# A change to a kernel

A Trainium2 kernel in Tile. Each change is traced through the code before it is run; then its result is given, and at the end why.

## The inputs

From the reference program:

~~~python
D_MODEL = 1024
BATCH = 1
SEQ = 1024
DEPTH = 1
ATTN_W = D_MODEL // 2
N_ATTN_HEADS = 8
HEAD_DIM = ATTN_W // N_ATTN_HEADS
POOL_W = D_MODEL - ATTN_W
POOL_WINDOWS = (2, 4, 8, 16)
POOL_C = POOL_W // len(POOL_WINDOWS)
IN_COLS = 3 * ATTN_W + N_ATTN_HEADS + POOL_W
D_FF = 2816
CONV_W = 3
Q_BLOCK = 128
EPS = 1e-6
kernel_name = "hybrid_fox_pool_convffn_adaln"
_drawn_inputs = setup_inputs
def setup_inputs(seed: int = 0) -> dict:
    key = jax.random.key(seed)
    ks = jax.random.split(key, 18)
    f32 = jnp.float32
    nrm = lambda k, shape, s: jax.random.normal(k, shape, f32) * s
    return {
        "x": nrm(ks[0], (BATCH, SEQ, D_MODEL), 1.0),
        "c": nrm(ks[1], (BATCH, D_MODEL), 1.0),
        "mod_w": nrm(ks[2], (DEPTH, D_MODEL, 6 * D_MODEL), 0.5 * D_MODEL ** -0.5),
        "mod_b": nrm(ks[3], (DEPTH, 6 * D_MODEL), 0.02),
        "norm1_g": 1.0 + nrm(ks[4], (DEPTH, D_MODEL), 0.02),
        "norm2_g": 1.0 + nrm(ks[5], (DEPTH, D_MODEL), 0.02),
        "w_in": nrm(ks[6], (DEPTH, D_MODEL, IN_COLS), D_MODEL ** -0.5),
        "b_f": jax.random.uniform(ks[7], (DEPTH, N_ATTN_HEADS), f32, 1.0, 6.0),
        "pool_w": nrm(ks[8], (DEPTH, len(POOL_WINDOWS), POOL_C, POOL_C), POOL_C ** -0.5),
        "pool_scale": 1.0 + nrm(ks[9], (DEPTH, POOL_W), 0.1),
        "w_out": nrm(ks[10], (DEPTH, ATTN_W + POOL_W, D_MODEL), (ATTN_W + POOL_W) ** -0.5),
        "ffn_up": nrm(ks[11], (DEPTH, D_MODEL, 2 * D_FF), D_MODEL ** -0.5),
        "ffn_conv_w": nrm(ks[12], (DEPTH, CONV_W, 2 * D_FF), CONV_W ** -0.5),
        "ffn_conv_b": nrm(ks[13], (DEPTH, 2 * D_FF), 0.02),
        "ffn_down": nrm(ks[14], (DEPTH, D_FF, D_MODEL), D_FF ** -0.5),
        "final_g": 1.0 + nrm(ks[15], (D_MODEL,), 0.02),
    }
def setup_inputs(seed=0):
    import zlib
    import numpy as np
    out = dict(_drawn_inputs(seed))
    spreads = {}
    factors = {'norm1_g': 8.0, 'norm2_g': 8.0, 'pool_scale': 3.004, 'ffn_conv_b': 8.0, 'final_g': 2.855}
    for name, (base, spread) in spreads.items():
        noise = np.random.default_rng([zlib.crc32(name.encode()), seed]).standard_normal(out[name].shape)
        drawn = base * np.exp(spread * noise) if base else spread * noise
        out[name] = __import__('jax').numpy.asarray(drawn.astype(out[name].dtype))
    for name, factor in factors.items():
        out[name] = (out[name] * factor).astype(out[name].dtype)
    return out
~~~

## The kernel

This version passes the check below. Parts that the changes do not touch are left out, as marked.

~~~python
from contextlib import ExitStack
import concourse.bass as bass
import concourse.tile as tile
from concourse import mybir
from concourse.masks import make_identity
from concourse._compat import with_exitstack
F32 = mybir.dt.float32
R = mybir.dt.float32r
BF16 = mybir.dt.bfloat16
AF = mybir.ActivationFunctionType
ALU = mybir.AluOpType
S = 1024
D = 1024
NH = 8
DH = 64
AW = 512
DFF = 2816
NF = DFF // 128
KT = D // 128
TT = S // 128
# ... lines 21 to 33 stand in the diff
    tc: tile.TileContext,
    x, c, mod_w, mod_b, norm1_g, norm2_g, w_in, b_f, pool_w, pool_scale,
    w_out, ffn_up, ffn_conv_w, ffn_conv_b, ffn_down, final_g, out,
):
    nc = tc.nc
    x = x[0]
    out = out[0]
    mod_w, mod_b, w_in, w_out = mod_w[0], mod_b[0], w_in[0], w_out[0]
    ffn_up, ffn_conv_w, ffn_conv_b, ffn_down = ffn_up[0], ffn_conv_w[0], ffn_conv_b[0], ffn_down[0]
    norm1_g, norm2_g, pool_w, pool_scale, b_f = norm1_g[0], norm2_g[0], pool_w[0], pool_scale[0], b_f[0]
    cp = ctx.enter_context(tc.tile_pool(name="cp", bufs=1))
    sb = ctx.enter_context(tc.tile_pool(name="sb", bufs=1))
# ... lines 46 to 49 left out
        return sb.tile(shape, dt, tag=tag, name=name, bufs=bufs)
    def Tv(name, shape=(128, 1024), dt=R):
        return T("v", list(shape), dt, name, 8)
    def Tqk(name, shape=(128, 1024), dt=R):
        return T("qk", list(shape), dt, name, 9)
    def Tp(name, shape=(128, 1024), dt=F32):
        return T("p", list(shape), dt, name, 5)
    def Tpt(name, shape=(128, 512), dt=R):
        return T("pt", list(shape), dt, name, 4)
    def Tfb(name):
        return T("fb", [128, 1024], F32, name, 2)
    def Tmx(name, shape=(128, 1024), dt=F32):
        return T("mx", list(shape), dt, name, 8)
    def Twr(name, shape=(128, 512), dt=F32):
        return T("wr", list(shape), dt, name, 3)
    def Tw(name, shape=(128, 512)):
        return T("w", list(shape), R, name, 6)
    def Ts(name, w, dt=F32):
        return T("sm", [128, 8], dt, name, 16)[:, 0:w]
    def S2(name):
        return ps["b"].tile([128, 1024], F32, tag="s2", name=name, bufs=2)
    def B1(name):
        if "b" in ps:
            return ps["b"].tile([128, 512], F32, tag="b1", name=name, bufs=4)
        return ps["a"].tile([128, 512], F32, tag="a1", name=name, bufs=8)
    def f(ap):
        return ap.bitcast(F32)
    mm = nc.tensor.matmul
# ... lines 78 to 90 left out
    ET = mybir.EngineType
    order = ExitStack()
    order.enter_context(tc.manual_schedule(engines={ET.PE}))
    startup = ExitStack()
    startup.enter_context(tc.manual_schedule(engines={ET.DVE, ET.Activation, ET.Pool}))
    loads = ExitStack()
    loads.enter_context(tc.manual_schedule(engines={ET.SP}))
# ... lines 98 to 101 left out
    HIb = sb.tile([128, KT, S], R, tag="hi", name="HIb", bufs=1)
    LOb = sb.tile([128, KT, S], R, tag="lo", name="LOb", bufs=1)
    HI = [HIb[:, k, :] for k in range(KT)]
    LO = [LOb[:, k, :] for k in range(KT)]
    xt = {}
    def load_x(t):
        xt[t] = Tmx(f"x{t}")
        nc.sync.dma_start(out=xt[t], in_=x[t * 128:(t + 1) * 128, :])
    UCOL = 3 * AW + NH
    su_cols = [0, AW, UCOL + 384]
    su_raw = {}
    su_w = [(Tv(f"suh{i}", (128, KT, 128)), Tv(f"sul{i}", (128, KT, 128))) for i in range(3)]
    def su_load(i, hf):
        raw = su_raw[i, hf] = Twr(f"sur{i}", (128, 4, 128))
        nc.sync.dma_start(out=raw, in_=w_in[hf * 512:(hf + 1) * 512, su_cols[i]:su_cols[i] + 128]
                          .rearrange("(k p) c -> p k c", p=128))
    def su_split(i, hf, eng):
        raw = su_raw[i, hf]
        h, l = su_w[i]
        h, l = h[:, hf * 4:hf * 4 + 4, :], l[:, hf * 4:hf * 4 + 4, :]
        nc.scalar.copy(out=h, in_=raw)
        eng.tensor_sub(out=l, in0=raw, in1=f(h))
    modv = mod_w.rearrange("(k p) (g j b) -> g j p k b", p=128, g=6, b=128)
    mst = {}
    def load_mod_d(j):
        st = []
        for hf in range(2):
            m = (Tqk if j < 4 else Tmx)("mst", (128, 4, 2, 128), F32)
            for g in range(2):
                nc.sync.dma_start(out=m[:, :, g, :], in_=modv[g, j][:, hf * 4:hf * 4 + 4, :])
            st.append(m)
        mst[j] = st
    wv_raw = {}
    wf_raw = cp.tile([128, KT, 8], F32, name="wf_raw")
    def load_wv(vh):
        r = []
        for hf in range(2):
            m = Tp("wvr", (128, 4, 256))
            nc.sync.dma_start(out=m, in_=w_in[hf * 512:(hf + 1) * 512, 2 * AW + vh * 256:2 * AW + vh * 256 + 256]
                              .rearrange("(k p) c -> p k c", p=128))
            r.append(m)
# ... lines 143 to 150 left out
    def warm(n):
        w = B1("warm")
        for _ in range(n):
            mm(w[:, 0:128], lhsT=identb, rhs=identb, start=True, stop=True)
    warm(WARM[0])
    colA = cp.tile([128, 64], F32, name="colA")
    pa = B1("pa")
# ... lines 158 to 164 left out
    ce = Ts("ce", 8)
    nc.scalar.activation(out=ce, in_=c_col, func=AF.Exp, scale=-1.0)
# ... lines 167 to 170 left out
    nc.vector.scalar_tensor_tensor(out=nb, in0=nb, scalar=1.0, in1=n1_col, op0=ALU.add, op1=ALU.mult)
    def rstd_a(ss, name, w=1):
        a = Ts(name + "a", w)
        y = Ts(name + "y", w)
        nc.vector.tensor_scalar(out=a, in0=ss, scalar1=1.0 / D, scalar2=EPS, op0=ALU.mult, op1=ALU.add)
        nc.scalar.activation(out=y, in_=a, func=AF.Sqrt)
        return a, y
    def rstd_b(a, y, name, w=1):
        t = Ts(name + "t", w)
        nc.vector.reciprocal(out=y, in_=y)
        nc.vector.tensor_mul(out=t, in0=y, in1=y)
        nc.vector.scalar_tensor_tensor(out=t, in0=t, scalar=-0.5, in1=a, op0=ALU.mult, op1=ALU.mult)
        nc.vector.scalar_tensor_tensor(out=y, in0=t, scalar=1.5, in1=y, op0=ALU.add, op1=ALU.mult)
# ... lines 184 to 188 left out
    def norm_sq(t):
        if t % 2 == 0:
            sst[t // 2] = Ts("ss", 2)
        junk = Tfb("junk")
        nc.scalar.activation(out=junk, in_=xt[t], func=AF.Square, accum_out=sst[t // 2][:, t % 2:t % 2 + 1])
    def norm_scale(t):
        a, y = rs[t // 2]
        rstd_b(a, y, "n1", 2)
        nc.vector.tensor_scalar(out=xt[t], in0=xt[t], scalar1=y[:, 0:1], scalar2=None, op0=ALU.mult)
        nc.gpsimd.tensor_scalar(out=xt[t + 1], in0=xt[t + 1], scalar1=y[:, 1:2], scalar2=1.0,
                                op0=ALU.mult, op1=ALU.mult)
    def norm_T(t, gs=range(4)):
        for g in gs:
            tp = nps[t, g] = B1("tp")
# ... lines 203 to 206 left out
    def norm_evac(t, g):
        for j in (2 * g, 2 * g + 1):
            if j not in xT:
                xT[j] = (Tp if j < 5 else Tv if j < 7 else Tqk)(f"xT{j}", (128, 1024), F32)
# ... lines 211 to 219 left out
    def mod_pe(j):
        pm = pms[j] = B1("pm")
        for g in range(2):
            for k in range(NV, KT):
                mm(pm[:, 0:2], lhsT=mst[j][1][:, k % 4, g, :], rhs=cact[:, k, 1 - g:3 - g],
                   start=g == 0 and k == NV, stop=False)
    def mod_dve(j, k0=0, k1=KT):
        if k0 == 0:
            accs[j] = Ts2("accd")
        acc = accs[j]
        for k in range(k0, k1):
            m = mst[j][k // 4][:, k % 4]
            if k == 0:
                nc.vector.tensor_scalar(out=acc, in0=m, scalar1=cact[:, 0, 1:2], scalar2=None, op0=ALU.mult)
            else:
                nc.vector.scalar_tensor_tensor(out=acc, in0=m, scalar=cact[:, k, 1:2], in1=acc,
                                               op0=ALU.mult, op1=ALU.add)
    def mod_end(j):
        fresh = j not in pms
        pm = B1("pm") if fresh else pms[j]
        for g in range(2):
            mm(pm[:, 0:2], lhsT=accs[j][:, g, :], rhs=one_z[:, 1 - g:3 - g], start=fresh and g == 0, stop=g == 1)
        nc.scalar.activation(out=A1[:, j:j + 1], in_=pm[:, 1:2], func=AF.Identity, scale=n1_col[:, j:j + 1],
                             bias=nb[:, j:j + 1])
        nc.scalar.activation(out=H1[:, j:j + 1], in_=pm[:, 0:1], func=AF.Identity, bias=mb_col[:, j:j + 1])
    def Ts2(name):
        return Tpt(name, (128, 2, 128), F32)
    def make_hT(j, ch, eng):
        sl = slice(ch * 512, (ch + 1) * 512)
        raw = xT[j][:, sl]
        t = (Tpt if j < 5 else Twr if ch == 0 else Tmx)("hf", (128, 512), F32)
        nc.scalar.activation(out=HI[j][:, sl], in_=raw, func=AF.Identity, scale=A1[:, j:j + 1], bias=H1[:, j:j + 1])
        nc.scalar.activation(out=t, in_=raw, func=AF.Identity, scale=A1[:, j:j + 1], bias=H1[:, j:j + 1])
        eng.tensor_sub(out=LO[j][:, sl], in0=t, in1=f(HI[j][:, sl]))
    def su_mm(j, ch, parts=(0, 1, 2)):
        if j == 0 and 0 in parts:
            su_ps.update({(i, ch): B1(f"psu{i}{ch}") for i in range(3)})
        for n in parts:
            w, act = ((0, HI), (0, LO), (1, HI))[n]
            for i in range(3):
                mm(su_ps[i, ch], lhsT=su_w[i][w][:, j, :], rhs=act[j][:, ch * 512:(ch + 1) * 512],
                   start=j == 0 and n == 0, stop=j == KT - 1 and n == 2)
    su_ps = {}
    su_dst = [lambda ch, i=i: su_ps[i, ch] for i in range(3)]
    dm = Ts("dm", 1)
    nc.scalar.activation(out=dm, in_=ones[:, 0:1], func=AF.Sqrt)
    def wv_gen(vh, r):
        n, g = (264, 3) if vh == 0 else (256, 4)
        mk = Tqk if vh == 0 else Tmx
        for k0 in range(0, KT, g):
            k1 = min(k0 + g, KT)
            h, l = mk("wvh", (128, g, n), R), mk("wvl", (128, g, n), R)
            for a in range(k0, k1):
                r.append((h[:, a - k0, :], l[:, a - k0, :]))
            a = k0
            while a < k1:
                b = min(k1, (a // 4 + 1) * 4)
                raw = wv_raw[vh][a // 4][:, a % 4:a % 4 + b - a, :]
                hh, ll = h[:, a - k0:b - k0, 0:256], l[:, a - k0:b - k0, 0:256]
                nc.scalar.copy(out=hh, in_=raw)
                nc.gpsimd.tensor_sub(out=ll, in0=raw, in1=f(hh))
                a = b
            if vh == 0:
                rf = wf_raw[:, k0:k1, :]
                hh, ll = h[:, 0:k1 - k0, 256:264], l[:, 0:k1 - k0, 256:264]
                nc.scalar.copy(out=hh, in_=rf)
                nc.vector.tensor_sub(out=ll, in0=rf, in1=f(hh))
            yield
    def make_wv(vh):
        r = []
        for _ in wv_gen(vh, r):
            pass
        return r
    rs = {}
    def norm_pair(t):
        rs[t // 2] = rstd_a(sst[t // 2], "n1", 2)
# ... lines 296 to 346 left out
    for j in range(4, KT):
        load_mod_d(j)
    load_wv(0)
    nc.sync.dma_start(out=wf_raw, in_=w_in[:, 3 * AW:3 * AW + 8].rearrange("(k p) c -> p k c", p=128))
    w0 = []
    w0g = wv_gen(0, w0)
    for j in range(KT):
        if j > 0:
            su_mm(j, 0, (0,))
        if j + 1 < KT:
            mod_end(j + 1)
            if j + 2 < KT:
# ... lines 359 to 361 left out
        if j + 1 < KT:
# ... lines 363 to 365 left out
        for i in {1: (0, 1), 2: (2,)}.get(j, ()):
            su_split(i, 1, nc.gpsimd)
        if j == 6:
            next(w0g, 0)
        su_mm(j, 1)
    next(w0g, 0)
# ... lines 372 to 381 left out
    pb = B1("pb")
    nc.tensor.transpose(pb[:, 0:100], rowsB[0:100, :], ident[0:100, 0:100])
    nc.tensor.transpose(pb[:, 100:188], rowsC[0:88, :], ident[0:88, 0:88])
    nc.vector.tensor_copy(out=colB, in_=pb[:, 0:188])
    n2_col, psc_col, cb_col = colB[:, 0:8], colB[:, 8:12], colB[:, 12:56]
    cw_col = [colB[:, 56 + 44 * w:56 + 44 * (w + 1)] for w in range(3)]
    bfb = cp.tile([128, NH], F32, name="bfb")
    nc.sync.dma_start(out=bfb, in_=b_f.partition_broadcast(128))
    invc = cp.tile([128, 16], F32, name="invc")
    for i in range(16):
# ... lines 392 to 437 stand in the diff
        elif g == 4:
            nc.vector.scalar_tensor_tensor(out=A2, in0=pmc, scalar=1.0, in1=mb_col[:, 32:40],
                                           op0=ALU.add, op1=ALU.add)
            nc.vector.tensor_mul(out=A2, in0=A2, in1=n2_col)
        else:
            col = Ts("gcol", 8)
            nc.vector.tensor_add(out=col, in0=pmc, in1=mb_col[:, 8 * g:8 * g + 8])
            yield
# ... lines 446 to 451 stand in the diff
    def wsplit(src, c0, hf):
        raw = Twr("wraw", (128, 4, 128))
        nc.sync.dma_start(out=raw, in_=src[hf * 512:(hf + 1) * 512, c0:c0 + 128].rearrange("(k p) c -> p k c", p=128))
        h, l = Tw("wh", (128, 4, 128)), Tw("wl", (128, 4, 128))
        nc.scalar.copy(out=h, in_=raw)
        nc.gpsimd.tensor_sub(out=l, in0=raw, in1=f(h))
        return h, l
    def unit_gen(src, c0, name, res):
        t = [B1(name), B1(name)]
        yield from unit_steps(src, c0, lambda ch: t[ch])
        res(lambda ch: t[ch])
        yield
    def unit_steps(src, c0, dst):
        for hf in range(2):
            h, l = wsplit(src, c0, hf)
            for k in range(4):
                kk = hf * 4 + k
                for ch in range(2):
                    for w, act, p0, p1 in ((h, HI, True, False), (h, LO, False, False), (l, HI, False, True)):
                        mm(dst(ch), lhsT=w[:, k, :], rhs=act[kk][:, ch * 512:(ch + 1) * 512],
                           start=kk == 0 and p0, stop=kk == KT - 1 and p1)
                        if (kk, ch) != (KT - 1, 1) or not p1:
                            yield
    def unit(src, c0, name):
        s = S2(name)
# ... lines 477 to 521 stand in the diff
        n = 264 if vh == 0 else 256
        for t in range(TT):
            if t % 4 == 0:
                for p in (2 * vh, 2 * vh + 1):
                    vt[p, t // 4] = Tv(f"vt{p}", (128, 4, 2, 128))
            pv = B1("psv")
            for k in range(KT):
                h, l = w[k]
                ts_ = slice(t * 128, (t + 1) * 128)
                mm(pv[:, 0:n], lhsT=HI[k][:, ts_], rhs=h, start=k == 0, stop=False)
                mm(pv[:, 0:n], lhsT=HI[k][:, ts_], rhs=l, start=False, stop=False)
                mm(pv[:, 0:n], lhsT=LO[k][:, ts_], rhs=h, start=False, stop=k == KT - 1)
            for i, p in enumerate((2 * vh, 2 * vh + 1)):
                v = vt[p, t // 4]
                src = pv[:, i * 128:(i + 1) * 128].rearrange("p (a b) -> p a b", b=64)
                nc.scalar.copy(out=v[:, t % 4, :, 0:64], in_=src)
                nc.vector.tensor_sub(out=v[:, t % 4, :, 64:128], in0=src, in1=f(v[:, t % 4, :, 0:64]))
            if vh == 0:
                nc.vector.tensor_add(out=fl[:, t, :], in0=pv[:, 256:264], in1=bfb)
            yield
    def chain(*gens):
        for g in gens:
            yield from g
    def take(gen, n):
        for _ in range(n):
            if next(gen, 1) == 1:
                return
    modg = chain(*(mod_vec_gen(g) for g in (2, 3, 4, 5)))
# ... lines 550 to 565 stand in the diff
    nc.vector.scalar_tensor_tensor(out=e_, in0=fl, scalar=-1.0, in1=fl, op0=ALU.mult, op1=ALU.min)
    nc.scalar.activation(out=e_, in_=e_, func=AF.Exp)
    nc.vector.tensor_scalar_add(u_, e_, 1.0)
    nc.scalar.activation(out=l_, in_=u_, func=AF.Ln)
    nc.vector.scalar_tensor_tensor(out=e_, in0=u_, scalar=-1.0, in1=e_, op0=ALU.add, op1=ALU.subtract)
    nc.vector.reciprocal(out=u_, in_=u_)
    nc.vector.tensor_mul(out=e_, in0=e_, in1=u_)
    nc.vector.tensor_sub(out=l_, in0=l_, in1=e_)
    for _ in range(3):
        take(v1, 1)
        take(modg, 1)
    lf = cp.tile([128, TT, NH], F32, name="lf")
    nc.vector.scalar_tensor_tensor(out=lf, in0=fl, scalar=0.0, in1=l_, op0=ALU.min, op1=ALU.subtract)
    pf = B1("pf")
    lf2 = lf.rearrange("p a b -> p (a b)")
    mm(pf[:, 0:64], lhsT=tri, rhs=lf2, start=True, stop=True)
    mm(pf[:, 64:128], lhsT=ones, rhs=lf2, start=True, stop=True)
    Fc = cp.tile([128, TT, NH], F32, name="Fc")
    run_ = Tpt("frun", (128, TT, NH), F32)
    nc.vector.tensor_copy(out=run_, in_=pf[:, 64:128].rearrange("p (a b) -> p a b", b=NH))
    for t in range(1, TT - 1):
        nc.vector.tensor_add(out=run_[:, t, :], in0=run_[:, t, :], in1=run_[:, t - 1, :])
    nc.vector.tensor_copy(out=Fc[:, 0, :], in_=pf[:, 0:8])
    nc.vector.tensor_add(out=Fc[:, 1:8, :], in0=pf[:, 8:64].rearrange("p (a b) -> p a b", b=NH), in1=run_[:, 0:7, :])
# ... lines 590 to 596 stand in the diff
    nc.vector.tensor_copy(out=FT, in_=pft[0:64, 0:128])
    fd = dr.tile([TT, NH, 128], F32, name="fd")
    nc.sync.dma_start(out=fd.rearrange("a b c -> (a b) c"), in_=FT)
    class Item:
        def __init__(self, h, ch):
            self.h, self.ch = h, ch
            self.p, self.hb = h // 2, h % 2
        def begin(self):
            h, p, ch = self.h, self.p, self.ch
            self.P = []
            if ch == 0:
                if self.hb == 0:
                    mixed[p] = Tmx(f"mix{p}")
                Fb = Tfb("Fb")
                nc.sync.dma_start(out=Fb.rearrange("p (a b) -> p a b", b=128),
                                  in_=fd[:, h, :].partition_broadcast(128))
# ... lines 613 to 619 stand in the diff
            pt = Tp("P")
            mns = []
            for n0 in range(0, L, 512):
                n1 = min(n0 + 512, L)
# ... lines 624 to 630 stand in the diff
                nc.vector.tensor_tensor_reduce(out=pt[:, n0:n1], in0=s[:, 0:n], in1=Fb[:, n0:n1], scale=1.0,
                                               scalar=3.0e38, op0=ALU.add, op1=ALU.min, accum_out=mn)
                mns.append(mn)
# ... lines 634 to 645 stand in the diff
            for kb in range(2):
                k0 = (2 * kp + kb) * 128
                if diag and kb == 1:
                    nc.tensor.transpose(tp[:, 256:384], P[1][:, k0:k0 + 128], ident)
                else:
                    for i in range(2):
                        o = kb * 256 + i * 128
                        nc.tensor.transpose(tp[:, o:o + 128], P[i][:, k0:k0 + 128], ident)
            W = 384 if diag else 512
            ph, pl = Tpt("ph"), Tpt("pl")
            nc.scalar.copy(out=ph[:, 0:W], in_=tp[:, 0:W])
            nc.vector.tensor_sub(out=pl[:, 0:W], in0=tp[:, 0:W], in1=f(ph[:, 0:W]))
            return ph, pl
        def values(self, kp, pp, lo):
            x_ = pp[lo]
            diag = kp == self.ch
            cc = self.ch % 2
            if cc == 0 and kp == 0 and not lo:
                pvs[self.h, self.ch // 2] = B1("pv")
            pv = pvs[self.h, self.ch // 2]
            for kb in range(2):
                b = 2 * kp + kb
                V = vt[self.p, b // 4][:, b % 4, self.hb, :]
                if diag and kb == 1:
                    o = pv[:, cc * 256 + 128:cc * 256 + 256]
                    sl = slice(256, 384)
                else:
# ... lines 673 to 723 stand in the diff
        po = pos[dh, t] = B1("po")
        for n, k in enumerate(KORD):
            h, l = wo[dh, k]
            mm(po, lhsT=HI[k][:, ts_], rhs=h, start=n == 0, stop=False)
            yield
            mm(po, lhsT=HI[k][:, ts_], rhs=l, start=False, stop=False)
            yield
            mm(po, lhsT=LO[k][:, ts_], rhs=h, start=False, stop=n == KT - 1)
            yield
    wog = [wo_gen(0, t) for t in range(4)]
    def wo_fill():
        for m in (15, 3, 3):
            for g in wog:
                for _ in range(m):
# ... lines 738 to 757 stand in the diff
            def fill(w):
                nonlocal q, npos
                m = min(q, -(-q * w // npos))
                take(src, m)
# ... lines 762 to 793 stand in the diff
    hns = {}
    def wo_finish(dh, t):
        ds_ = slice(dh * 512, (dh + 1) * 512)
        if dh == 0:
            x1.append(Tqk(f"x1{t}", (128, 1024), F32))
            nc.sync.dma_start(out=x1[t], in_=x[t * 128:(t + 1) * 128, :])
        tmp = Tpt("ot", (128, 512), F32)
        nc.vector.tensor_mul(out=tmp, in0=pos[dh, t], in1=g1b[:, ds_])
        nc.vector.tensor_add(out=x1[t][:, ds_], in0=x1[t][:, ds_], in1=tmp)
        if dh == 1:
            xn = Tp("xn")
            ss = Ts("ss2", 1)
            nc.scalar.activation(out=xn, in_=x1[t], func=AF.Square, accum_out=ss)
            y = rstd_of(ss, "n2")
            nc.vector.tensor_scalar(out=xn, in0=x1[t], scalar1=y, scalar2=None, op0=ALU.mult)
            hns[t] = xn
    def make_h2T(t):
        ts_ = slice(t * 128, (t + 1) * 128)
        xn = hns[t]
        hn = Tp("hn")
        for g in range(2):
            tp = B1("tp2")
# ... lines 816 to 818 left out
            for q in range(4):
                j = g * 4 + q
                o, i_ = hn[:, j * 128:(j + 1) * 128], tp[:, q * 128:(q + 1) * 128]
                if g == 0:
                    nc.scalar.activation(out=o, in_=i_, func=AF.Identity, scale=A2[:, j:j + 1], bias=H2[:, j:j + 1])
                else:
                    nc.vector.tensor_scalar(out=o, in0=i_, scalar1=A2[:, j:j + 1], scalar2=H2[:, j:j + 1],
                                            op0=ALU.mult, op1=ALU.add)
        hv = hn.rearrange("p (a b) -> p a b", b=128)
        nc.scalar.copy(out=HIb[:, :, ts_], in_=hv)
        eng = nc.gpsimd if t < 6 else nc.vector
        eng.tensor_sub(out=LOb[:, :, ts_], in0=hv, in1=f(HIb[:, :, ts_]))
    for t in range(4):
        take(wog[t], 3)
        wo_finish(0, t)
    take(wo_gen(0, 4), 99)
    wo_finish(0, 4)
    load_wo(1, 0, Tmx)
    ps_ctx.close()
    ps["b"] = ctx.enter_context(tc.tile_pool(name="psb", bufs=1, space=bass.MemoryType.PSUM))
    for t in range(5, TT):
        take(wo_gen(0, t), 99)
        wo_finish(0, t)
        load_wo(1, t - 4, Tmx if t < 7 else Tv)
    for t in range(TT):
        take(wo_gen(1, t), 99)
# ... lines 845 to 851 left out
    def conv(s, jj, name):
        t = Tp(name)
        nc.scalar.activation(out=t, in_=s, func=AF.Identity, scale=cw_col[2][:, jj:jj + 1], bias=cb_col[:, jj:jj + 1])
        for sh, w in ((1, 1), (2, 0)):
            nc.vector.scalar_tensor_tensor(out=t[:, sh:S], in0=s[:, 0:S - sh], scalar=cw_col[w][:, jj:jj + 1],
                                           in1=t[:, sh:S], op0=ALU.mult, op1=ALU.add)
        return t
    act = {}
    def up(j):
# ... lines 861 to 871 left out
        ah, al = Tmx("ah", dt=R), Tmx("al", dt=R)
        nc.scalar.copy(out=ah, in_=tv)
        nc.vector.tensor_sub(out=al, in0=tv, in1=f(ah))
        act[j] = (ah, al)
    def up_first():
        s = [S2("sg"), S2("sv")]
        w = []
        for g in range(2):
            h, l = Tv("w0h", (128, KT, 128)), Tv("w0l", (128, KT, 128))
            for hf in range(2):
                raw = Twr("wraw", (128, 4, 128))
                nc.sync.dma_start(out=raw, in_=ffn_up[hf * 512:(hf + 1) * 512, g * DFF:g * DFF + 128]
                                  .rearrange("(k p) c -> p k c", p=128))
                ks = slice(hf * 4, hf * 4 + 4)
                nc.scalar.copy(out=h[:, ks, :], in_=raw)
                nc.gpsimd.tensor_sub(out=l[:, ks, :], in0=raw, in1=f(h[:, ks, :]))
            w.append((h, l))
        for ch in range(2):
            sl = slice(ch * 512, (ch + 1) * 512)
            for g in range(2):
                h, l = w[g]
                for k in range(KT):
                    for ww, a_, first, last in ((h, HI, True, False), (h, LO, False, False), (l, HI, False, True)):
                        mm(s[g][:, sl], lhsT=ww[:, k, :], rhs=a_[k][:, sl],
                           start=k == 0 and first, stop=k == KT - 1 and last)
# ... lines 897 to 900 left out
    def load_wd(j):
        h, l = Tv("wdh"), Tv("wdl")
        for dh in range(2):
            ds_ = slice(dh * 512, (dh + 1) * 512)
            raw = Twr("wdr")
            nc.sync.dma_start(out=raw, in_=ffn_down[j * 128:(j + 1) * 128, ds_])
            nc.gpsimd.tensor_mul(out=raw, in0=raw, in1=g2b[:, ds_])
            nc.scalar.copy(out=h[:, ds_], in_=raw)
            nc.gpsimd.tensor_sub(out=l[:, ds_], in0=raw, in1=f(h[:, ds_]))
        wd[j] = (h, l)
    fin = {}
    def down(js, tiles, last=False):
        for t in tiles:
            ts_ = slice(t * 128, (t + 1) * 128)
            for dh in range(2):
                ds_ = slice(dh * 512, (dh + 1) * 512)
                pd = B1("pd")
                for n, j in enumerate(js):
                    ah, al = act[j]
                    h, l = wd[j]
                    mm(pd, lhsT=ah[:, ts_], rhs=h[:, ds_], start=n == 0, stop=False)
                    mm(pd, lhsT=ah[:, ts_], rhs=l[:, ds_], start=False, stop=False)
                    mm(pd, lhsT=al[:, ts_], rhs=h[:, ds_], start=False, stop=n == len(js) - 1)
                nc.vector.tensor_add(out=x1[t][:, ds_], in0=x1[t][:, ds_], in1=pd)
                if last:
                    if dh == 0:
                        o = Tp("ofin")
                        ss = Ts("ss3", 2)
                        fin[t] = (o, ss)
                    nc.scalar.activation(out=o[:, ds_], in_=x1[t][:, ds_], func=AF.Square,
                                         accum_out=ss[:, dh:dh + 1])
            if last and t > 0:
                finish(t - 1)
    def finish(t):
        o, ss = fin[t]
        st = Ts("st3", 1)
        nc.vector.tensor_add(out=st, in0=ss[:, 0:1], in1=ss[:, 1:2])
        y = rstd_of(st, "n3")
        for dh in range(2):
            ds_ = slice(dh * 512, (dh + 1) * 512)
            nc.vector.scalar_tensor_tensor(out=o[:, ds_], in0=x1[t][:, ds_], scalar=y, in1=fgb[:, ds_],
                                           op0=ALU.mult, op1=ALU.mult)
            nc.sync.dma_start(out=out[t * 128:(t + 1) * 128, ds_], in_=o[:, ds_])
    G = 2
    groups = [list(range(a, a + G)) for a in range(0, NF, G)]
    for n, js in enumerate(groups):
# ... lines 947 to 955 left out
    finish(TT - 1)
_INS = ['x', 'c', 'mod_w', 'mod_b', 'norm1_g', 'norm2_g', 'w_in', 'b_f', 'pool_w', 'pool_scale', 'w_out',
        'ffn_up', 'ffn_conv_w', 'ffn_conv_b', 'ffn_down', 'final_g']
_OUTS = [((1, S, D), 'float32')]
def kernel(**inputs):
# ... lines 961 to 963 left out
    from concourse import mybir as _mybir
    from concourse.bass_utils import run_bass_kernel_spmd as _run
    nc = _bacc.Bacc("TRN2", target_bir_lowering=False, num_devices=1, dynamic_dma_scratch_size=1024)
    arrays, args = {}, []
    for name in _INS:
        a = _np.ascontiguousarray(inputs[name])
        arrays[f"in_{name}_dram"] = a
        args.append(nc.dram_tensor(f"in_{name}_dram", a.shape, _mybir.dt.from_np(a.dtype), kind="ExternalInput").ap())
    for i, (shape, dtype) in enumerate(_OUTS):
        dt = _mybir.dt.from_np(_np.dtype(dtype))
        args.append(nc.dram_tensor(f"out_{i}_dram", shape, dt, kind="ExternalOutput").ap())
# ... lines 975 to 979 left out
~~~

## The check

Each version is built for the chip and then run in the instruction-level simulator with its race detector on. The run must end, and the outputs must be finite and agree with the reference within bounds. A version can fail by a data race, a semaphore race, a deadlock, NaN or inf, wrong values, a read of memory that it has not written, or a refusal by the build. The simulator fills memory that was never written with NaN and refuses most reads of bytes that still belong to an earlier tile. Tile gives a tile its slot at its first write; tiles of one tag take their slots in the order in which the code first writes them, while other ready work may be reordered; a deadlock over slots is found when the kernel is built.

## Change 1, to the kernel above

~~~diff
--- before.py
+++ after.py
@@ -21,13 +21,16 @@
 EPS = 1e-6
 BIG = 1e30
 WINS = (2, 4, 8, 16)
-QUOTA = [3 * q for q in [5, 6, 7, 9, 5] + [3, 5, 6, 2, 3, 5, 6, 2] * 2 + [5, 7, 9, 5, 6, 7, 9] + [5, 6, 8, 9]]
+ZORD = ('q1', 'k1', 'q2', 'k2', 'u2', 'q3', 'k3', 'u1', 'u0')
+NB = (1, 1)
+ENG = {mybir.EngineType.DVE, mybir.EngineType.Activation}
+QUOTA = [3 * q for q in [5, 6, 7, 9, 5] + [4, 6, 7, 3] * 4 + [5, 6, 8, 3, 4, 6] + [7, 3, 5, 6, 7]]
 WARM = (16, 80, 15, 15, 10)
 NV = 6
 LOJ = 7
 SPLIT_AT = 27
-WO_AT = 28
-WOL = {22: 0, 24: 1, 26: 2, 27: 3}
+WO_AT = 27
+WOL = {22: 0, 24: 1, 25: 2, 26: 3}
 @with_exitstack
 def kernel_body(
     ctx: ExitStack,
@@ -392,46 +395,62 @@
         nc.gpsimd.memset(invc[:, i:i + 1], 1.0 / (i + 1))
     mixed = {}
     qk = {}
-    def evac_q(p, psq):
+    def evac_q_gen(p, psq):
         qs = [Tqk(f"qa{p}"), Tqk(f"qb{p}")]
+        lo = Tqk(f"ql{p}")
         for ch in range(2):
             sl = slice(ch * 512, (ch + 1) * 512)
-            for q, a, b in ((qs[0], 0, 64), (qs[1], 64, 0)):
-                src = psq(ch)[a:a + 64, :]
-                nc.scalar.activation(out=q[a:a + 64, sl], in_=src, func=AF.Copy, scale=-0.125)
-                nc.vector.scalar_tensor_tensor(out=q[b:b + 64, sl], in0=src, scalar=-0.125,
-                                               in1=f(q[a:a + 64, sl]), op0=ALU.mult, op1=ALU.subtract)
-        qk[p] = qs
-    def evac_k(p, psk):
-        r = [Tqk(f"k{n}{p}") for n in range(4)]
+            nc.scalar.activation(out=qs[0][:, sl], in_=psq(ch), func=AF.Copy, scale=-0.125)
+        yield
         for ch in range(2):
             sl = slice(ch * 512, (ch + 1) * 512)
-            for i, (a, b) in enumerate(((0, 64), (64, 0))):
-                kh, kl = r[2 * i], r[2 * i + 1]
-                src = psk(ch)[a:a + 64, :]
-                nc.scalar.copy(out=kh[a:a + 64, sl], in_=src)
-                nc.vector.tensor_sub(out=kl[a:a + 64, sl], in0=src, in1=f(kh[a:a + 64, sl]))
-        for i, (a, b) in enumerate(((0, 64), (64, 0))):
-            for kk in r[2 * i:2 * i + 2]:
-                nc.sync.dma_start(out=f(kk[b:b + 64, :]), in_=f(kk[a:a + 64, :]))
-        qk[p] += r
+            nc.vector.scalar_tensor_tensor(out=lo[:, sl], in0=psq(ch), scalar=-0.125, in1=f(qs[0][:, sl]),
+                                           op0=ALU.mult, op1=ALU.subtract)
+        nc.sync.dma_start(out=f(qs[1][64:128, :]), in_=f(qs[0][64:128, :]))
+        nc.sync.dma_start(out=f(qs[1][0:64, :]), in_=f(lo[64:128, :]))
+        nc.sync.dma_start(out=f(qs[0][64:128, :]), in_=f(lo[0:64, :]))
+        qk[p] = qs
+        yield
+    def evac_k_gen(p, psk):
+        k0, k1, kl = [Tqk(f"k{n}{p}") for n in range(3)]
+        for ch in range(2):
+            sl = slice(ch * 512, (ch + 1) * 512)
+            nc.scalar.copy(out=k0[:, sl], in_=psk(ch))
+        yield
+        for ch in range(2):
+            sl = slice(ch * 512, (ch + 1) * 512)
+            nc.vector.tensor_sub(out=kl[:, sl], in0=psk(ch), in1=f(k0[:, sl]))
+        nc.sync.dma_start(out=f(k1[64:128, :]), in_=f(k0[64:128, :]))
+        nc.sync.dma_start(out=f(k1[0:64, :]), in_=f(k0[64:128, :]))
+        nc.sync.dma_start(out=f(k0[64:128, :]), in_=f(k0[0:64, :]))
+        qk[p] += [k0, k1, kl]
+        yield
     md = dr.tile([2, D], F32, name="md")
     A2 = cp.tile([128, 8], F32, name="A2")
     H2 = cp.tile([128, 8], F32, name="H2")
     def mod_vec_gen(g):
         acc = Tmx("macc")
+        rows = []
         for k in range(KT):
-            m = Tmx("mrow")
-            nc.sync.dma_start(out=m, in_=mod_w[k * 128:(k + 1) * 128, g * D:(g + 1) * D])
+            while len(rows) < min(k + 2, KT):
+                m = Tmx("mrow")
+                r = len(rows) * 128
+                nc.sync.dma_start(out=m, in_=mod_w[r:r + 128, g * D:(g + 1) * D])
+                rows.append(m)
+            if k == 0:
+                yield
+            m = rows[k]
             if k == 0:
                 nc.vector.tensor_scalar(out=acc, in0=m, scalar1=cact[:, 0, 1:2], scalar2=None, op0=ALU.mult)
             else:
                 nc.vector.scalar_tensor_tensor(out=acc, in0=m, scalar=cact[:, k, 1:2], in1=acc,
                                                op0=ALU.mult, op1=ALU.add)
             yield
+        yield
         pm = B1("pmv")
         for j in range(KT):
             mm(pm[:, 2 * j:2 * j + 2], lhsT=acc[:, j * 128:(j + 1) * 128], rhs=ones[:, 0:2], start=True, stop=True)
+        yield
         pmc = pm[:, 0:16].rearrange("p (j two) -> p j two", two=2)[:, :, 0]
         if g == 3:
             nc.vector.tensor_add(out=H2, in0=pmc, in1=mb_col[:, 24:32])
@@ -446,6 +465,7 @@
             pg = B1("pg")
             nc.tensor.transpose(pg[0:8, 0:128], col, ident)
             gr = Tpt("gr", (8, 128), F32)
+            yield
             nc.vector.tensor_copy(out=gr, in_=pg[0:8, 0:128])
             nc.sync.dma_start(out=md[0 if g == 2 else 1, :].rearrange("(a b) -> a b", b=128), in_=gr)
         yield
@@ -477,45 +497,49 @@
         for _ in unit_steps(src, c0, lambda ch: s[:, ch * 512:(ch + 1) * 512]):
             pass
         return s
-    def pool_group(g, us, mk):
+    def pool_gen(g, us):
         w = WINS[g]
         u = Tmx(f"mix{4 + g}")
+        mixed[4 + g] = u
         for ch in range(2):
             nc.scalar.copy(out=u[:, ch * 512:(ch + 1) * 512], in_=us(ch))
+        yield
         cur = u
         sh = 1
         while sh < w:
-            nx = mk("pw", dt=F32)
+            nx = Tqk("pw", dt=F32)
             nc.gpsimd.tensor_add(out=nx[:, sh:S], in0=cur[:, sh:S], in1=cur[:, 0:S - sh])
-            nc.vector.tensor_copy(out=nx[:, 0:sh], in_=cur[:, 0:sh])
+            nc.gpsimd.tensor_copy(out=nx[:, 0:sh], in_=cur[:, 0:sh])
             cur = nx
             sh *= 2
-        nc.vector.tensor_mul(out=cur[:, 0:w - 1], in0=cur[:, 0:w - 1], in1=invc[:, 0:w - 1])
-        nc.vector.tensor_sub(out=cur[:, 0:w - 1], in0=cur[:, 0:w - 1], in1=u[:, 0:w - 1])
+            yield
+        raw = Twr("pwr", (128, 128))
+        nc.sync.dma_start(out=raw, in_=pool_w[g])
+        yield
+        whl = Twr("pwh", (128, 256), R)
+        wh, wl = whl[:, 0:128], whl[:, 128:256]
+        nc.scalar.copy(out=wh, in_=raw)
+        nc.gpsimd.tensor_sub(out=wl, in0=raw, in1=f(wh))
+        nc.gpsimd.tensor_mul(out=cur[:, 0:w - 1], in0=cur[:, 0:w - 1], in1=invc[:, 0:w - 1])
+        nc.gpsimd.tensor_sub(out=cur[:, 0:w - 1], in0=cur[:, 0:w - 1], in1=u[:, 0:w - 1])
+        yield
         nc.vector.scalar_tensor_tensor(out=cur[:, w - 1:S], in0=cur[:, w - 1:S], scalar=1.0 / w, in1=u[:, w - 1:S],
                                        op0=ALU.mult, op1=ALU.subtract)
-        raw = Twr("pwr", (128, 128))
-        nc.sync.dma_start(out=raw, in_=pool_w[g])
-        wh, wl = Tw("pwh", (128, 128)), Tw("pwl", (128, 128))
-        nc.scalar.copy(out=wh, in_=raw)
-        nc.vector.tensor_sub(out=wl, in0=raw, in1=f(wh))
-        d = []
-        def split():
-            dh, dl = Tqk("dh"), Tqk("dl")
-            nc.scalar.copy(out=dh, in_=cur)
-            nc.vector.tensor_sub(out=dl, in0=cur, in1=f(dh))
-            d.extend((dh, dl))
-        def finish():
-            dh, dl = d
-            for ch in range(2):
-                sl = slice(ch * 512, (ch + 1) * 512)
-                pp = B1("pp")
-                mm(pp, lhsT=wh, rhs=dh[:, sl], start=True, stop=False)
-                mm(pp, lhsT=wh, rhs=dl[:, sl], start=False, stop=False)
-                mm(pp, lhsT=wl, rhs=dh[:, sl], start=False, stop=True)
-                nc.scalar.activation(out=u[:, sl], in_=pp, func=AF.Copy, scale=psc_col[:, g:g + 1])
-        mixed[4 + g] = u
-        return split, finish
+        yield
+        dh, dl = Tqk("dh"), Tqk("dl")
+        nc.scalar.copy(out=dh, in_=cur)
+        yield
+        nc.vector.tensor_sub(out=dl, in0=cur, in1=f(dh))
+        yield
+        for ch in range(2):
+            sl = slice(ch * 512, (ch + 1) * 512)
+            pp = B1("pp")
+            mm(pp, lhsT=wh, rhs=dh[:, sl], start=True, stop=False)
+            mm(pp, lhsT=wh, rhs=dl[:, sl], start=False, stop=False)
+            mm(pp, lhsT=wl, rhs=dh[:, sl], start=False, stop=True)
+            yield
+            nc.scalar.activation(out=u[:, sl], in_=pp, func=AF.Copy, scale=psc_col[:, g:g + 1])
+            yield
     vt = {}
     fl = cp.tile([128, TT, NH], F32, name="fl")
     def v_gen(vh, w):
@@ -550,16 +574,17 @@
     next(w0g, 0)
     next(w0g, 0)
     load_wv(1)
-    evac_q(0, su_dst[0])
+    take(evac_q_gen(0, su_dst[0]), 9)
     v0 = v_gen(0, w0)
     for _ in range(TT):
         take(v0, 1)
         take(modg, 1)
     take(v0, 1)
-    evac_k(0, su_dst[1])
+    take(evac_k_gen(0, su_dst[1]), 9)
     w1 = make_wv(1)
     v1 = v_gen(1, w1)
-    pool3 = pool_group(3, su_dst[2], Tqk)
+    pool3 = pool_gen(3, su_dst[2])
+    take(pool3, 5)
     def t64(name):
         return Tpt(name, (128, TT, NH), F32)
     e_, u_, l_ = t64("lfe"), t64("lfu"), t64("lfl")
@@ -590,7 +615,6 @@
     for _ in range(2):
         take(v1, 1)
         take(modg, 1)
-    pool3[0]()
     pft = B1("pft")
     nc.tensor.transpose(pft[0:64, 0:128], Fc.rearrange("p a b -> p (a b)"), ident)
     FT = Tpt("FT", (64, 128), F32)
@@ -613,7 +637,8 @@
                 fbs[h] = Fb
         def scores(self, b):
             i = 2 * self.ch + b
-            Q, Kh, Kl = qk[self.p][self.hb], qk[self.p][2 + 2 * self.hb], qk[self.p][3 + 2 * self.hb]
+            Q, Kh, Kl = qk[self.p][self.hb], qk[self.p][2 + self.hb], qk[self.p][4]
+            hs = slice(self.hb * 64, self.hb * 64 + 64)
             Fb = fbs[self.h]
             L = (i + 1) * 128
             q = Q[:, i * 128:(i + 1) * 128]
@@ -624,7 +649,7 @@
                 n = n1 - n0
                 s = B1("s")
                 mm(s[:, 0:n], lhsT=q, rhs=Kh[:, n0:n1], start=True, stop=False)
-                mm(s[:, 0:n], lhsT=q, rhs=Kl[:, n0:n1], start=False, stop=n1 < L)
+                mm(s[:, 0:n], lhsT=q[hs, :], rhs=Kl[hs, n0:n1], start=False, stop=n1 < L)
                 if n1 == L:
                     mm(s[:, n - 128:n], lhsT=identb, rhs=maskb, start=False, stop=True)
                 mn = Ts("mn", 1)
@@ -634,12 +659,18 @@
             if len(mns) > 1:
                 mn = Ts("mn", 1)
                 nc.vector.tensor_tensor(out=mn, in0=mns[0], in1=mns[1], op=ALU.min)
-            rs, ri = Ts("rs", 1), Ts("ri", 1)
-            nc.scalar.activation(out=pt[:, 0:L], in_=pt[:, 0:L], func=AF.Exp, scale=-1.0, bias=mn, accum_out=rs)
+            self.P.append((pt[:, 0:L], mn))
+        def exp(self, b):
+            pt, mn = self.P[b]
+            rs = Ts("rs", 1)
+            nc.scalar.activation(out=pt, in_=pt, func=AF.Exp, scale=-1.0, bias=mn, accum_out=rs)
+            self.P[b] = pt, rs
+        def norm(self, b):
+            pt, rs = self.P[b]
+            ri = Ts("ri", 1)
             nc.vector.reciprocal(out=ri, in_=rs)
-            nc.gpsimd.tensor_scalar(out=pt[:, 0:L], in0=pt[:, 0:L], scalar1=ri, scalar2=1.0,
-                                    op0=ALU.mult, op1=ALU.mult)
-            self.P.append(pt)
+            nc.gpsimd.tensor_scalar(out=pt, in0=pt, scalar1=ri, scalar2=1.0, op0=ALU.mult, op1=ALU.mult)
+            self.P[b] = pt
         def trans(self, kp):
             P, diag = self.P, kp == self.ch
             tp = B1("tpp")
@@ -673,51 +704,108 @@
                     o = pv[:, cc * 256:cc * 256 + 256]
                     sl = slice(kb * 256, kb * 256 + 256)
                 mm(o, lhsT=V, rhs=x_[:, sl], start=b == 0 and not lo, stop=bool(lo and diag and kb == 1))
-            if diag and cc == 1 and lo:
+        def out_gen(self):
+            if self.ch % 2:
                 half = self.ch // 2
+                pv = pvs[self.h, half]
                 tv = Tpt("tv", (64, 512), F32)
                 nc.scalar.copy(out=tv, in_=pv[64:128, :])
+                yield
                 nc.vector.tensor_add(out=mixed[self.p][self.hb * 64:self.hb * 64 + 64, half * 512:(half + 1) * 512],
                                      in0=pv[0:64, :], in1=tv)
+                yield
     fbs, pvs = {}, {}
     take(v1, 99)
     items = [Item(h, ch) for h in range(NH) for ch in range(4)]
     NI = len(items)
-    later = {}
-    now = [0]
-    def at(n, fn):
-        later.setdefault(min(n, NI - 1), []).append(fn)
-    def pool_at(pg, g):
-        n = now[0] + (1 if g == 0 else 2)
-        at(n, pg[0])
-        at(n + 1, pg[1])
+    urgent, pools, lazy = [], [], []
+    def bg(nu, nl):
+        for tasks, n in ((urgent, nu), (pools if pools else lazy, nl)):
+            while tasks and n > 0:
+                if next(tasks[0], 1) == 1:
+                    tasks.pop(0)
+                else:
+                    n -= 1
+    units = []
+    for n in ZORD:
+        p = int(n[1])
+        c0 = {"q": p * 128, "k": AW + p * 128, "u": UCOL + p * 128}[n[0]]
+        units.append((n, p, c0))
+    wready = []
+    def w_gen(c0, hf):
+        raw = Twr("wraw", (128, 4, 128))
+        nc.sync.dma_start(out=raw, in_=w_in[hf * 512:(hf + 1) * 512, c0:c0 + 128]
+                          .rearrange("(k p) c -> p k c", p=128))
+        yield
+        h, l = Tw("wh", (128, 4, 128)), Tw("wl", (128, 4, 128))
+        nc.scalar.copy(out=h, in_=raw)
+        nc.gpsimd.tensor_sub(out=l, in0=raw, in1=f(h))
+        wready.append((h, l))
+        yield
+    HORD = (1, 0)
+    def w_next():
+        for n, p, c0 in units:
+            for hf in HORD:
+                yield w_gen(c0, hf)
+    w_it = w_next()
+    def w_push():
+        g = next(w_it, None)
+        if g:
+            next(g)
+            urgent.append(g)
     def z_fill():
-        for p in range(1, 4):
-            yield from unit_gen(w_in, p * 128, "zq", lambda s: evac_q(p, s))
-            yield from unit_gen(w_in, AW + p * 128, "zk", lambda s: evac_k(p, s))
-        for g in (2, 1, 0):
-            yield from unit_gen(w_in, UCOL + g * 128, "zu",
-                                lambda s: pool_at(pool_group(g, s, Tqk), g))
+        for n, p, c0 in units:
+            t = [B1("z"), B1("z")]
+            for i, hf in enumerate(HORD):
+                w_push()
+                while not wready:
+                    print("WLATE", n)
+                    assert urgent
+                    bg(1, 0)
+                h, l = wready.pop(0)
+                for m in range(4):
+                    k = 3 - m if hf == 1 else m
+                    kk = hf * 4 + k
+                    for ch in range(2):
+                        for w, act, p0, p1 in ((h, HI, True, False), (h, LO, False, False), (l, HI, False, True)):
+                            mm(t[ch], lhsT=w[:, k, :], rhs=act[kk][:, ch * 512:(ch + 1) * 512],
+                               start=i == 0 and m == 0 and p0, stop=i == 1 and m == 3 and p1)
+                            if not (i == 1 and m == 3 and ch == 1 and p1):
+                                yield
+            dst = lambda ch, t=t: t[ch]
+            if n[0] == "u":
+                g = pool_gen(p, dst)
+                next(g)
+                pools.append(g)
+            else:
+                urgent.insert(0, (evac_q_gen if n[0] == "q" else evac_k_gen)(p, dst))
+            yield
     filler = z_fill()
     quota = QUOTA
-    def split_mixed(m, chs=(0, 1)):
+    def split_gen(m, chs=(0, 1)):
         for ch in chs:
             sl = slice(ch * 512, (ch + 1) * 512)
             nc.scalar.copy(out=HI[m][:, sl], in_=mixed[m][:, sl])
+            yield
             nc.vector.tensor_sub(out=LO[m][:, sl], in0=mixed[m][:, sl], in1=f(HI[m][:, sl]))
+        yield
     KORD = (7, 0, 1, 2, 6, 5, 4, 3)
     wo = {}
     def load_wo(dh, n, mk):
+        take(load_wo_gen(dh, n, mk), 9)
+    def load_wo_gen(dh, n, mk):
         ds_ = slice(dh * 512, (dh + 1) * 512)
         h2_, l2_ = mk("woh", (128, 2, 512), R), mk("wol", (128, 2, 512), R)
         for i in range(2):
             k = KORD[2 * n + i]
             raw = Twr("wor")
             nc.sync.dma_start(out=raw, in_=w_out[k * 128:(k + 1) * 128, ds_])
+            yield
             h, l = h2_[:, i, :], l2_[:, i, :]
             nc.scalar.copy(out=h, in_=raw)
             nc.gpsimd.tensor_sub(out=l, in0=raw, in1=f(h))
             wo[dh, k] = (h, l)
+            yield
     pos = {}
     def wo_gen(dh, t):
         ts_ = slice(t * 128, (t + 1) * 128)
@@ -738,20 +826,29 @@
                     next(g)
                     yield
     wofill = wo_fill()
-    at(1, pool3[1])
     def attention():
+        for _ in range(2):
+            w_push()
+        bg(9, 0)
+        pools.append(pool3)
+        lazy.append(modg)
         for n in range(2):
             items[n].begin()
-            items[n].scores(0)
-            items[n].scores(1)
+            for b in range(2):
+                items[n].scores(b)
+            for b in range(2):
+                items[n].exp(b)
+            for b in range(2):
+                items[n].norm(b)
+        late = []
         for n, it in enumerate(items):
-            now[0] = n
             nx = items[n + 2] if n + 2 < NI else None
             if n == SPLIT_AT:
                 take(filler, 999)
-                at(NI - 2, lambda: split_mixed(3, (0,)))
+                bg(9, 0)
                 for k in KORD[:-1]:
-                    at(n + (0 if k not in (5, 4) else 1 if k == 5 else 2), lambda k=k: split_mixed(k))
+                    lazy.append(split_gen(k))
+                lazy.append(split_gen(3, (0,)))
             src = filler if n < WO_AT else wofill
             q = quota[n]
             npos = 3 + 3 * it.ch
@@ -762,32 +859,65 @@
                 q -= m
                 npos -= w
             if nx:
+                while len(qk.get(nx.p, ())) < 5:
+                    if not urgent:
+                        print("LATE", n)
+                        take(filler, 3)
+                    bg(1, 0)
                 nx.begin()
                 nx.scores(0)
             pp = it.trans(0)
+            for g in late:
+                take(g, 1)
+            if nx:
+                nx.exp(0)
+            bg(*NB)
             for kp in range(1, it.ch + 1):
                 p2 = it.trans(kp)
+                if kp == 1:
+                    for g in late:
+                        take(g, 9)
+                    late = []
+                    if nx:
+                        nx.norm(0)
                 fill(2)
                 it.values(kp - 1, pp, 0)
                 fill(1)
                 it.values(kp - 1, pp, 1)
                 pp = p2
+                bg(*NB)
             if nx:
                 nx.scores(1)
+                if it.ch == 0:
+                    for g in late:
+                        take(g, 9)
+                    late = []
+                    nx.norm(0)
+                nx.exp(1)
+            for g in late:
+                take(g, 9)
+            late = []
             fill(2)
             it.values(it.ch, pp, 0)
             fill(1)
             it.values(it.ch, pp, 1)
-            if n < 26:
-                take(modg, 1)
-            for fn in later.pop(n, []):
-                fn()
+            if nx:
+                late.append(norm_gen(nx))
+            late.append(it.out_gen())
             if n in WOL:
-                load_wo(0, WOL[n], Tv if WOL[n] < 3 else Tmx)
-    attention()
+                urgent.append(load_wo_gen(0, WOL[n], Tv if WOL[n] < 3 else Tmx))
+        for g in late:
+            take(g, 9)
+        bg(99, 99)
+        bg(99, 99)
+    def norm_gen(it):
+        it.norm(1)
+        yield
+    with tc.manual_schedule(engines=ENG):
+        attention()
     take(wofill, 999)
     take(modg, 99)
-    split_mixed(3, (1,))
+    take(split_gen(3, (1,)), 9)
     g1b = Tfb("g1b")
     nc.sync.dma_start(out=g1b, in_=md[0, :].partition_broadcast(128))
     x1 = []
~~~

### Trace

1. The hunks in order.
 - Constants: new `ZORD`, `NB`, `ENG`; new `QUOTA`; `WO_AT` 28 to 27; `WOL` now `{22: 0, 24: 1, 25: 2, 26: 3}`.
 - `evac_q_gen`/`evac_k_gen`: three `qk` tiles each, halves moved by DMA.
 - `mod_vec_gen`: prefetched `mrow` (tag `mx`), more yields.
 - `pool_gen`: a generator; `pw`, `dh`, `dl` in `qk`, `whl` in `wr`, `pp` in `a1`.
 - Start of attention: `take(...)` wrappers, `take(pool3, 5)`.
 - `Item`: K=64 matmul on `q[hs, :]`; `exp`, `norm` and `out_gen` separated.
 - Queues `urgent`, `pools`, `lazy` drained by `bg`; `z_fill` rewritten; `split_gen`, `load_wo_gen`.
 - `attention()` runs under `tc.manual_schedule(engines=ENG)`, so DVE and ACT keep code order; PE is already ordered.

2. Are the Q and K layouts right? `qs[0]` ends as hi0 in rows 0:64 and, from `lo[0:64, :]`, lo0 in rows 64:128. `qs[1]` ends as lo1, hi1. `k0` becomes hi0, hi0 and `k1` hi1, hi1, with `k1` read out of `k0[64:128]` before that half is overwritten; Tile orders these accesses. `q[hs, :]` is the hi part of head hb and `Kl[hs]` its lo part. The product is (hi+lo)·Khi + hi·Klo. Correct.

3. The K=64 matmul shares a bank with K=128 matmuls. The Trainium skill's PSUM page reports a collision for two row tiles of one tiling mode in one bank × quadrant. Each `s` tile receives one 64-row tile position only, `hs` being constant per item, so that case does not arise within an `s` tile.

4. Do the counts agree? A unit gives 8·2·3 = 48 takes, nine units 432. The first 27 quotas sum to 32+80+32 = 144, times 3 = 432. The rest sum to 28·3 = 84 = 4·(15+3+3). Length is 5+16+6+5 = 32. The filler ends with item 26.

5. Tag `qk`, 9 slots. Scores run two items ahead, so pair 0's head 0 is finished at n=1. At n=5 the live tiles are qb0, k10, kl0, qa1, qb1, plus three new k tiles: 8. At n=18: qb2, k12, kl2, `dh`, `dl` plus three q3 tiles: 8. At n=21: three old, two q3, three k3: 8. Fits.

6. Tag `pt`, 4 slots. For ch=2, `trans(0)` holds 2, `out_gen` writes `tv` (3), `trans(1)` writes `ph` (4), then `pl` on DVE needs a fifth, while the add that frees `tv` is later on DVE. Does this lock? PE has finished the transposes and can go on to `it.values(kp - 1, pp, 0)`, which frees `ph` of kp=0, provided that a new `pv` bank is free.
 - n=18: z 2+2, old and new `pv`, `tp`, `pp` = 8 of 8 `a1` banks.
 - n=30: `po` 4, old and new `pv`, `tp`, the paused `pm` = 8 of 8.
 Both close, without margin.

7. Tag `wr`, 3 slots. `whl` could lock against pending raw tiles. For pool3 (n=1) the same `bg` first consumes the pending raw; for u2 (last positioned `bg` of n=15) none is pending; for u1 (n=25) one `wor` has just been consumed. Closes.

8. Tag `mx`, 8 slots (`T("mx", ..., 8)`). Who frees a `mixed` tile? Its last accessors are in `split_gen(m)`: `nc.scalar.copy(out=HI[m]...)` and the DVE subtract reading `mixed[m]`. No such generator is created before `n == SPLIT_AT` (27), and those created there are appended to `lazy` after `bg(9, 0)`.

9. Which `mixed` tiles are written by the end of n=26?
 - mix7 before attention (`take(pool3, 5)`).
 - mix0, mix1, mix2 by their `out_gen` over items 1 to 23.
 - mix6 at take 240 (n=14), mix5 at take 384 (n=23).
 - mix3: item 25 (h=6, ch=1) queues `out_gen` in `late`; n=26 runs it.
 - mix4: unit u0 ends at take 432 in n=26; `next(g)` writes `u` through the two ACT copies.
 That is eight live tiles, all 8 slots. `macc` and the `mrow` tiles are already released, so they neither help nor hurt.

10. Does anything ask `mx` for a ninth slot before the splits? End of n=26: `urgent.append(load_wo_gen(0, WOL[n], Tv if WOL[n] < 3 else Tmx))` with `WOL[26]` = 3, so `Tmx`. It asks for `woh` and `wol`.
 Urgent steps: the n=24 load has 4 steps, two in n=25 and two in n=26. The third `bg` of n=26 pops it and takes step 1 of the n=25 load. At n=27, `take(filler, 999)` finds the filler spent and `bg(9, 0)` allows nine steps: three for load 2, four for load 3. So `nc.scalar.copy(out=h, in_=raw)` into the `Tmx` `woh` is issued here.

11. Can that copy get a slot? Every `mx` slot belongs to a `mixed` tile, and each of those has an ACT copy in `split_gen` still ahead in code. ACT is in `ENG`, so code order is its order, and `woh` cannot be overtaken by those copies. ACT waits for a slot; the slot waits for a later ACT instruction. This is a cycle on every schedule. Could DMA, PE or Pool break it? Pool only writes or reads these tiles in pool steps, and no tile is released before all its accessors have run, the split's ACT copy among them. No.
 In the earlier version `split_mixed(k)` for k=7,0,1,2,6 was emitted at the end of n=27 before `load_wo` index 3, freeing five slots first.

12. A second fault, further on: with `WO_AT = 27`, `wofill` emits `mm(po, lhsT=HI[k][:, ts_], ...)` for k=7 during n=27. `bg` uses `(pools if pools else lazy, nl)`, and u0 was just appended to `pools` with ten steps against four `bg` calls in n=27. No `split_gen` is emitted in n=27, so these matmuls would read the old hT contents of `HI[7]`: finite, wrong values. The build stops before that could be seen.

13. Ranking: the `mx` cycle is certain and is met when the build allocates slots; the stale `HI` read would need a build that succeeds. The tight but closing sums in steps 6 and 7 add nothing earlier. The forecast is that the build finds a deadlock: ACT's write of the fourth weight tile `woh` waits for a `mixed` tile that only later ACT copies release.

Verdict before the run: it deadlocks (chance of passing: 3 in 100).

### Result

The version deadlocked.

~~~text
DeadlockException: Deadlock detected!
Tile pwr_4364 (needed by I-4365, InstDMACopy from kernel.py::517) is waiting for a slot of tag 'wr' of pool 'sb' (bufs=3); all of that tag's slots are held by pwh_4013, wor_4154, wor_4158.
Tile woh_4152 (needed by I-4156, InstTensorCopy from kernel.py::805) is waiting for a slot of tag 'mx' of pool 'sb' (bufs=8); all of that tag's slots are held by mix0_1536, mix1_2148, mix2_2901, mix3_3657, mix4_4141, mix5_3854, mix6_2978, mix7_1223.
If the tiles on a line above must be live at the same time, raise bufs= for their tag or give some of them another tag.
  line 1105, in kernel: with _tile.TileContext(nc, schedule_with_timeline_sim=True) as tc:
~~~

## Trying a fix

Steps 10 and 11: `woh_4152`, written by I-4156, finds all 8 `mx` slots held by `mix0` to `mix7`. Its uncopied raws `wor_4154` and `wor_4158`, with `pwh_4013`, fill `wr`, so `pwr_4364` waits too. Step 12's late splits need the same move.

~~~diff
--- before.py
+++ after.py
@@ -846,8 +846,12 @@
             if n == SPLIT_AT:
                 take(filler, 999)
+                for k in KORD[:5]:
+                    take(split_gen(k), 9)
+                take(modg, 99)
                 bg(9, 0)
-                for k in KORD[:-1]:
+                for k in KORD[5:-1]:
                     lazy.append(split_gen(k))
                 lazy.append(split_gen(3, (0,)))
+            nb = (1, 2) if n >= SPLIT_AT else NB
             src = filler if n < WO_AT else wofill
             q = quota[n]
@@ -872,5 +876,5 @@
             if nx:
                 nx.exp(0)
-            bg(*NB)
+            bg(*nb)
             for kp in range(1, it.ch + 1):
                 p2 = it.trans(kp)
@@ -886,5 +890,5 @@
                 it.values(kp - 1, pp, 1)
                 pp = p2
-                bg(*NB)
+                bg(*nb)
             if nx:
                 nx.scores(1)
~~~

Five splits now precede the `woh` copy, so five `mx` slots come free, and precede `wofill`'s reads of k = 7, 0, 1, 2, 6. At two steps per `bg`, split 5 ends in n=30 before take 61 and split 4 in n=31 before take 73. Draining `modg` frees a bank for n=30. Risks: a miscounted step, which would give wrong values, or another tight slot in `pt` or `a1` after n=27. Chance of passing: 80 in 100.

The patched version passed the check.

The pass confirms that the slot cycle is gone; the patched version was not run on a chip. The patch cures the fault: the splits of 7, 0, 1, 2 and 6 now precede both the `woh` copy and `wofill`'s reads. It gives up spreading these five over `bg` calls through the `lazy` queue. Load 3 placed behind two splits would also free its slots. `take(modg, 99)` and the `nb` rate were not tested alone.

## Why change 1 failed

Under `manual_schedule(engines=ENG)` a slot must not be awaited ahead of its own release on an engine kept in code order. The rule comes from the code, and the build's message bears it out. Before the change, `split_mixed` for 7, 0, 1, 2 and 6 was emitted ahead of `load_wo` index 3, at the end of item 27.

On a chip. The build stops while the instructions are being ordered, so no program exists and nothing reaches a chip.

The trace in hindsight. The forecast was right, and steps 8 to 11 decided it. Recounts agree: 144·3 = 432 filler takes, and seven of the nine urgent steps used, three and then four.

Step 7 tested `wr` for pool3, u2 and u1 but not u0, whose load the message very likely lists, there as a consequence. Step 12 leaves out that u1 still has four steps queued, which fill item 27's four `bg` calls; its conclusion holds more firmly. Its stale `HI[7]` read was never run, and the patched version removes it by emitting that split before `wofill` starts.

The patched version empties `modg` at item 27, so its pass does not test step 6's total of eight banks at n=30. Step 6's sum at n=30 is not settled for the failing version by a stopped build.

To carry over. When weight loads and the splits that free their slots move into separate queues under a fixed ACT order, list the holders of the shared tag at the load's first write and check that enough of their last ACT readers come earlier in code. A queue drained eagerly, as by `bg(9, 0)`, can overtake the one that does the freeing.
